# A change to a kernel

A Trainium2 kernel in raw Bass. Each change is traced through the code before it is run; then its result is given, and at the end why.

## The inputs

From the reference program:

~~~python
D_MODEL = 1024
BATCH = 1
SEQ = 256
DEPTH = 1
D_MIX = D_MODEL
N_MIXERS = 4
GROUP_W = D_MIX // N_MIXERS
CONF_KERNEL = 31
CONF_GROUPS = 4
GN_EPS = 1e-5
SCONV_KERNEL = 3
ATT_HEADS = 4
HEAD_DIM = GROUP_W // ATT_HEADS
MOBA_BLOCK = 256
MOBA_TOP_K = 3
Q_BLOCK = 128
LRU_BLOCKS = 4
LRU_BLOCK_W = GROUP_W // LRU_BLOCKS
LRU_CONV = 4
LRU_C = 8.0
D_FF = 4 * D_MODEL
RMS_EPS = 1e-6
CONF_COLS = 2 * GROUP_W
SC_COLS = 3 * GROUP_W
ATT_COLS = 3 * GROUP_W
LRU_COLS = 2 * GROUP_W
IN_COLS = CONF_COLS + SC_COLS + ATT_COLS + LRU_COLS
DEPTH_2 = 2
N_META = 16
N_A_LAYERS = DEPTH_2 // 2
N_B_LAYERS = DEPTH_2 - N_A_LAYERS
POOL_WINDOWS = (2, 4, 8, 16)
POOL_GROUP = D_MODEL // len(POOL_WINDOWS)
SB_HEADS = 16
SB_HEAD_DIM = D_MODEL // SB_HEADS
PEER_HEADS = 8
PEER_N_KEYS = 128
PEER_N_EXPERTS = PEER_N_KEYS * PEER_N_KEYS
PEER_TOPK = 16
PEER_QUERY_DIM = 256
PEER_HALF = PEER_QUERY_DIM // 2
PEER_CHUNK = 16
EPS = 1e-6
_drawn_inputs = setup_inputs
def setup_inputs(seed=0):
    out = dict(first_inputs(seed))
    for name, value in second_inputs(seed + 1).items():
        if name != "x":
            out[name + "_2"] = value
    return out
def setup_inputs(seed=0):
    import zlib
    import numpy as np
    out = dict(_drawn_inputs(seed))
    spreads = {}
    factors = {'conf_dw_b': 2.699,
     'conf_gn_b': 4.446,
     'lru_ba': 8.0,
     'lru_bx': 8.0,
     'norm_mix_2': 6.02,
     'norm_ffn_2': 3.685,
     'kv_norm_2': 6.039,
     'k_norm_2': 8.0,
     'q_norm_2': 8.0}
    for name, (base, spread) in spreads.items():
        noise = np.random.default_rng([zlib.crc32(name.encode()), seed]).standard_normal(out[name].shape)
        drawn = base * np.exp(spread * noise) if base else spread * noise
        out[name] = __import__('jax').numpy.asarray(drawn.astype(out[name].dtype))
    for name, factor in factors.items():
        out[name] = (out[name] * factor).astype(out[name].dtype)
    return out
~~~

## The kernel

This version passes the check below. Parts that the changes do not touch are left out, as marked.

~~~python
import math
from contextlib import ExitStack
import concourse.bass as bass
from concourse import mybir
F32, BF16 = mybir.dt.float32, mybir.dt.bfloat16
I32, U32 = mybir.dt.int32, mybir.dt.uint32
ALU = mybir.AluOpType
ACT = mybir.ActivationFunctionType
X = mybir.AxisListType.X
P = 128
BANK = 512
D = 1024
KD = D // P
T = 256
NT = T // P
META = 16
L = META + T
GW = 256
NC = GW // P
DFF = 4096
CHUNK = 512
FT = CHUNK // P
CONF_K, SC_K, LRU_K = 31, 3, 4
ATT_H, HD = 4, 64
LRU_C = 8.0
EPS, GN_EPS = 1e-6, 1e-5
PH, KEYS, TOPK = 8, 128, 16
EXPERTS = KEYS * KEYS
RING = 8
RING_W = 6
DEEP = 8
NEG = -1.0e30
MASKED = -3.0e38
POOL_GROUPS = 4
V_CONF = 0
V_SC = V_CONF + CONF_K * NC
V_LRUW = V_SC + SC_K * NC
V_DWB = V_LRUW + LRU_K * NC
V_GNG, V_GNB, V_LRUB, V_BA, V_BX, V_LAM = (V_DWB + NC * i for i in range(1, 7))
V_CHAN = V_LAM + NC
G_PREMIX, G_PREMLP, G_MIX0, G_KV, G_MIX1, G_FFN0 = (V_CHAN + KD * i for i in range(6))
V_GAIN = 6 * KD
V_K = V_CHAN + V_GAIN
V_Q = V_K + 1
VECS = V_Q + 1
def program(nc, x, vectors, w_in, lru_wa, lru_wx, w_out, post_mix_g, mlp_w1, mlp_w2, post_mlp_g, meta_tokens, norm_ffn,
            pool_w, pool_scale, w_kv, w_q, w_o, peer_wq, peer_keys, peer_uv, out):
    ctx = ExitStack()
    with ctx:
        def sb(name, shape, dt=F32):
            return ctx.enter_context(nc.sbuf_tensor(name, shape, dt))
        named, count = {}, {}
        def S(name):
            if name not in named:
                named[name] = nc.alloc_semaphore(name=name)
                count[name] = 0
            return named[name]
        def forget(kept):
            gone = [name for name in named if name not in kept]
            nc.clear_and_free_semaphores([named.pop(name) for name in gone])
            for name in gone:
                del count[name]
            nc.all_engine_barrier()
        def step(engine, instruction, signals):
            instruction.then_inc(S(signals), 1)
            count[signals] += 1
            engine.wait_ge(S(signals), count[signals])
        W = 16912
# ... lines 69 to 109 left out
        ps = ctx.enter_context(nc.psum_tensor("ps", [P, 8 * BANK], F32))
        def bank(b, n=1):
            return ps[:, BANK * b:BANK * (b + n)]
        def cut(ap, lo, a, b):
            return ap[:, lo:lo + a * b].rearrange("p (a b) -> p a b", a=a)
        win = [cut(big, 4096 * c, KD, CHUNK) for c in range(5)]
        wout = cut(big, 5 * 4096, KD, D)
# ... lines 117 to 143 left out
        QUADS = 4
        TOK = P // QUADS
        keys_t0 = gb[:, :, :].rearrange("p a (j n) -> p (a j) n", n=KEYS)
        hnt = cut(big, 6144, KD, L)
        pooled = cut(big, 13312, KD, L)
        poolw = cut(big, 4096, 2 * POOL_GROUPS, GW)
        scale_row, ffn0_row = hn[:, 1, :], four_times[:, :, :].rearrange("p k n -> p (k n)")
# ... lines 151 to 153 left out
        band, before = cut(ua, 2048, POOL_GROUPS, P), cut(ua, 2560, POOL_GROUPS, META)
# ... lines 155 to 165 left out
        UP_BANKS = 2
# ... lines 167 to 179 left out
        Z = (META + P, L)
        tanh = [cut(big, W + 10368, 4, z) for z in Z]
        keep = [cut(big, W + 11456, 4, z + 1) for z in Z]
        wt = cut(big, W + 12548, 2, 4 * P)
        q_in = cut(big, W + 12548, KD, P)
        wt_meta = cut(big, W + 13572, 2, 2 * P)
        qt1 = cut(big, W + 10368, 2 * PH, P)
        k_t, q_t = cut(ua, 0, KD, L), cut(ua, KD * L, KD, P)
        v_meta = gb[0:META, 1, :]
        keys_t1 = cut(sc, 0, 2 * PH, KEYS)
        ring_at = [8320, 10368, 12416, 14464, 2048, 0, None, 4096]
        MOVING = 6
        early_slot, late_slot = hn[:, :, :].rearrange("p t d -> p (t d)"), big[:, W + 14336:W + 16384]
        X_TILES = [(P, t, META + P * t) for t in range(NT)]
        META_TILE = (META, NT, 0)
        def normed(t):
            return (ffn0_rows, late_rows)[t]
        def tile_banks(t):
            return bank(2 * t, 2)
        def act_squares(act, rows, t, tag, scratch):
            step(act, nc.scalar.activation(scratch[0:rows], h[0:rows, t, :], ACT.Square,
                                           accum_out=stats[0:rows, t:t + 1]), "act_order")
            act_root_mean(act, rows, t, tag)
        def act_root_mean(act, rows, t, tag):
            step(act, nc.scalar.activation(stats[0:rows, 6 + t:7 + t], stats[0:rows, t:t + 1], ACT.Sqrt, scale=1.0 / D,
                                           bias=eps_col[0:rows]), tag + "_std")
        def act_squares_by_halves(act, t, ready, tag, scratch):
            for half in range(2):
                cols = slice(BANK * half, BANK * (half + 1))
                act.wait_ge(S(ready), half + 1)
                step(act, nc.scalar.activation(scratch[:, cols], h[:, t, cols], ACT.Square,
                                               accum_out=stats[:, (t, 5)[half]:(t, 5)[half] + 1]), "act_order")
                if half == 0:
                    step(act, nc.scalar.activation(stats[:, t:t + 1], stats[:, t:t + 1], ACT.Identity, scale=1.0 / D,
                                                   bias=eps_col[:]), "act_order")
            step(act, nc.scalar.activation(stats[:, 6 + t:7 + t], stats[:, 5:6], ACT.Sqrt, scale=1.0 / D,
                                           bias=stats[:, t:t + 1]), tag + "_std")
        def half_squares(act, t, tag, source, ready):
            for half in range(2):
                ready(half)
                step(act, nc.scalar.activation(squares[:, BANK * half:BANK * (half + 1)], source(half), ACT.Square,
                                               accum_out=stats[:, (t, 5)[half]:(t, 5)[half] + 1]), tag + "_halves")
            act.wait_ge(S(tag + "_bias"), 1)
            step(act, nc.scalar.activation(stats[:, 6 + t:7 + t], stats[:, 5:6], ACT.Sqrt, scale=1.0 / D,
                                           bias=stats[:, t:t + 1]), tag + "_std")
        def dve_inverse_rms(dve, n, rows, t, tag):
            dve.wait_ge(S(tag + "_std"), n + 1)
            step(dve, nc.vector.reciprocal(stats[0:rows, 9 + t:10 + t], stats[0:rows, 6 + t:7 + t]), "dve_order")
        def zero_products(pe, n):
            for _ in range(n):
                nc.tensor.matmul(cut(bank(4), 0, 4, P), zeros[:], zeros[:].unsqueeze(1).broadcast_to([P, 4, P]),
                                 start=True, stop=True)
        def ffn0_transposes(pe, t, j, b):
            for k in range(4 * j, 4 * j + 4):
                last = nc.tensor.transpose(bank(b)[:, P * (k % 4):P * (k % 4 + 1)], normed(t)[:, P * k:P * (k + 1)], ident[:])
            last.then_inc(S("ffn0_t"), 1)
        def ffn0_transposes_out(dve, t, j, b):
            at = first_column(t)
            dve.wait_ge(S("ffn0_t"), 2 * t + j + 1)
            nc.vector.tensor_copy(hnt[:, 4 * j:4 * j + 4, at:at + P], cut(bank(b), 0, 4, P)).then_inc(S("ffn0_t_out"), 1)
        def head_transposes(pe, j):
            pe.wait_ge(S("h1"), j + 1)
            for c in range(4):
                k = 4 * j + c
                last = nc.tensor.transpose(bank(j)[:, TOK * c:TOK * (c + 1)], h[0:TOK, 0, P * k:P * (k + 1)],
                                           ident[0:TOK, 0:TOK])
            last.then_inc(S("head_t"), 1)
        def head_transposes_out(dve, j):
            dve.wait_ge(S("head_t"), j + 1)
            gain = vec[:, G_FFN0 + 4 * j:G_FFN0 + 4 * j + 4].unsqueeze(2).broadcast_to([P, 4, TOK])
            nc.vector.tensor_tensor(head_cols[:, 4 * j:4 * j + 4, :], cut(bank(j), 0, 4, TOK), gain, ALU.mult)\
                .then_inc(S("head_cols_ready"), 1)
        def tile_units(layer, t):
            return [(layer, t, g, half) for g in range(QUADS) for half in range(2)]
        UNITS = tile_units(0, 0) + tile_units(0, 1) + tile_units(1, 0) + tile_units(1, 1)
        L0_UNITS = 16
        META_UNIT = len(UNITS)
        SPLIT, SLOTS = TOPK * L0_UNITS, TOPK * len(UNITS)
        SLOT_MOVES = 7 * TOPK
        def first_column(t):
            return META + P * t
        def opens_group(u):
            return u == 0 or UNITS[u][:3] != UNITS[u - 1][:3]
        def closes_group(u):
            return u + 1 == len(UNITS) or opens_group(u + 1)
        def group_of(u):
            return sum(opens_group(i) for i in range(u + 1)) - 1
        def slots_done(engine, name, n):
            layer = 0 if n <= SPLIT else 1
            engine.wait_ge(S(f"{name}{layer}"), n - SPLIT * layer)
        def pair_row(n):
            if n % RING == MOVING:
                return early_slot if n < SLOT_MOVES else late_slot
            at = ring_at[n % RING]
            return big[:, at:at + 2 * D]
        def loaded(n):
            return S(f"pair{n % RING}_loaded{n // SPLIT}")
        def loads_of(n):
            return 16 * (n % SPLIT // RING + 1)
        rows_x = bank(2, 2)
        def ffn0_norm(dve, t):
            dve.wait_ge(S("ffn0_std"), t + 1)
            step(dve, nc.vector.reciprocal(stats[:, 9 + t:10 + t], stats[:, 6 + t:7 + t]), "ffn0_scale")
            step(dve, nc.vector.scalar_tensor_tensor(normed(t), h[:, t, :], stats[:, 9 + t:10 + t], ffn0_row,
                                                     ALU.mult, ALU.mult), "ffn0_normed")
        def query_bank(u):
            return bank(4 if u < 2 else 4 + u % 2)
        def queries_pe(pe, u):
            _, t, g, half = UNITS[u]
            at = first_column(t) + TOK * g
            if u == 1:
                pe.wait_ge(S("ffn0_t_out"), 2)
            if u == 8:
                pe.wait_ge(S("ffn0_t_out"), 4)
            if u in (1, 2):
                pe.wait_ge(S("q_rows_out"), u)
            elif u == 3:
                pe.wait_ge(S("h1"), 4)
            elif u > 3:
                pe.wait_ge(S("q_rows_out"), u - 1)
            for k in range(KD):
                if u == 0 and k % 4 == 0:
                    pe.wait_ge(S("head_cols_ready"), k // 4 + 1)
                if u == 0 and k == 2:
                    head_transposes(pe, 1)
                if u == 0 and k == 6:
                    pe.wait_ge(S("ffn0_scale"), 1)
                    nc.tensor.matmul(bank(5)[:, 0:1], select[:], stats[:, 9:10], start=True, stop=True)\
                        .then_inc(S("scale_spread"), 1)
                cols_k = head_cols[:, k, :] if u == 0 else hnt[:, k, at:at + TOK]
                for j in range(QUADS):
                    cols = D * half + 256 * j
                    last = nc.tensor.matmul(query_bank(u)[TOK * j:TOK * (j + 1), 0:256], cols_k,
                                            wq_peer[:, k, cols:cols + 256], start=(k == 0), stop=(k == KD - 1))
            last.then_inc(S("q_rows_done"), 1)
        def queries_act(act, u):
            if u == 0:
                act.wait_ge(S("scale_spread"), 1)
                step(act, nc.scalar.activation(head_scale, bank(5)[:, 0:1], ACT.Copy), "act_order")
            act.wait_ge(S("q_rows_done"), u + 1)
            if u >= 2:
                act.wait_ge(S("q_t"), u - 1)
            nc.scalar.activation(q_rows[u % 2], query_bank(u)[:, 0:256], ACT.Copy, scale=head_scale if u == 0 else 1.0)\
                .then_inc(S("q_rows_out"), 1)
        def query_columns_pe(pe, u):
            pe.wait_ge(S("q_rows_out"), u + 1)
            if u >= 1:
                pe.wait_ge(S("q_out"), u)
            for p in range(2):
                last = nc.tensor.transpose(bank(6)[:, P * p:P * (p + 1)], q_rows[u % 2][:, P * p:P * (p + 1)], ident[:])
            last.then_inc(S("q_t"), 1)
        def query_columns_act(act, u):
            act.wait_ge(S("q_t"), u + 1)
            if u >= 2:
                act.wait_ge(S("ffn0_scores_done"), u - 1)
            nc.scalar.activation(q_cols[u % 2], bank(6)[:, 0:256], ACT.Copy).then_inc(S("q_out"), 1)
        def scores0_pe(pe, u):
            half = UNITS[u][3]
            pe.wait_ge(S("q_out"), u + 1)
            if u >= 1:
                pe.wait_ge(S("ffn0_scores_out"), u)
            for j in range(QUADS):
                for p in range(2):
                    last = nc.tensor.matmul(bank(7)[TOK * j:TOK * (j + 1), P * p:P * (p + 1)],
                                            q_cols[u % 2][:, P * p + TOK * j:P * p + TOK * (j + 1)],
                                            keys_t0[:, 2 * (QUADS * half + j) + p, :], start=True, stop=True)
            last.then_inc(S("ffn0_scores_done"), 1)
        def scores0_act(act, u):
            act.wait_ge(S("ffn0_scores_done"), u + 1)
            if u == 0:
                act.wait_ge(S("half_found"), 2)
            nc.scalar.activation(scores[:, u, :], bank(7)[:, 0:256], ACT.Copy).then_inc(S("ffn0_scores_out"), 1)
        FIRST = 2
        def peer_head_pe(pe, other_sums, other_products):
            pe.wait_ge(S("peer_wq0_loaded"), 32)
            queries_pe(pe, 0)
            query_columns_pe(pe, 0)
            pe.wait_ge(S("keys0_loaded"), 16)
            scores0_pe(pe, 0)
            pe.wait_ge(S("ffn0_normed"), 1)
            pe.wait_ge(S("gain1_used"), 2 * NT)
            for half in range(2):
                last = nc.tensor.matmul(bank(2 + half), select[:], ffn0_rows[:, BANK * half:BANK * (half + 1)],
                                        start=True, stop=True)
            last.then_inc(S("rows_ready"), 1)
            for j in range(2):
                ffn0_transposes(pe, 0, j, j)
            zero_products(pe, 12)
            pe.wait_ge(S("ffn0_scores_out"), 1)
            other_sums()
            queries_pe(pe, 1)
            other_products()
            query_columns_pe(pe, 1)
            scores0_pe(pe, 1)
        def peer_head_act(act):
            act_squares_by_halves(act, 0, "h1", "ffn0", ua[:, 0:D])
            queries_act(act, 0)
            query_columns_act(act, 0)
            act.wait_ge(S("x2"), 3)
            act_squares(act, P, 1, "pool", ua[:, 0:D])
            scores0_act(act, 0)
            queries_act(act, 1)
            query_columns_act(act, 1)
            scores0_act(act, 1)
        def late_units(x):
            def unit(at):
                u = at if at < 8 else at - 1
                return u if FIRST <= u < L0_UNITS and at != 8 else None
            return [unit(FIRST + x - back) for back in (2, 1, 0)]
        def late_queries_pe(pe, x):
            if x in (5, 6):
                pe.wait_ge(S("ffn0_normed"), 2)
                if x == 6:
                    pe.wait_ge(S("ffn0_t_out"), 3)
                ffn0_transposes(pe, 1, x - 5, 1)
            for piece, u in zip((scores0_pe, query_columns_pe, queries_pe), late_units(x)):
                if u is not None:
                    piece(pe, u)
        def late_queries_act(act, x):
            for piece, u in zip((scores0_act, query_columns_act, queries_act), late_units(x)):
                if u is not None:
                    piece(act, u)
        META_SCORES = 16
        def score_slot(u):
            return u if u < L0_UNITS else META_SCORES if u == META_UNIT else PH + u % PH
        def scores_ready(dve, u):
            if u == META_UNIT:
                return
            if u < L0_UNITS:
                dve.wait_ge(S("ffn0_scores_out"), u + 1)
            else:
                _, t, _, half = UNITS[u]
                dve.wait_ge(S("f_scores_out"), 2 * t + half + 1)
        HALF = TOPK // 2
        def first_experts(dve):
            v = nc.vector
            dve.wait_ge(S("ffn0_scores_done"), 1)
            for half in range(2):
                own = bank(7)[:, P * half:P * (half + 1)]
                v.max(half_v[:, half, 0:HALF], own)
                dve.drain()
                v.max_index(half_i[:, half, 0:HALF], half_v[:, half, 0:HALF], own).then_inc(S("half_found"), 1)
                dve.drain()
                if half == 0:
                    v.tensor_scalar(half_f[:, 0, 0:HALF], half_i[:, 0, 0:HALF], KEYS, None, ALU.mult)
            v.tensor_scalar(expert[:, 0, 0:1], half_i[:, 1, 0:1], half_f[:, 0, 0:1], None, ALU.add)\
                .then_inc(S("first_experts_ready"), 1)
            v.tensor_copy(half_f[:, 1, 0:HALF], half_i[:, 1, 0:HALF])
            square = [P, HALF, HALF]
            sums = work[:, 2, 0:HALF * HALF]
            v.tensor_tensor(sums.rearrange("p (i j) -> p i j", i=HALF), half_v[:, 0, 0:HALF].unsqueeze(2).broadcast_to(square),
                            half_v[:, 1, 0:HALF].unsqueeze(1).broadcast_to(square), ALU.add)
            dve.drain()
            v.max(best[:, 0, 0:HALF], sums)
            dve.drain()
            v.max_index(best_at[:, 0:HALF], best[:, 0, 0:HALF], sums)
            dve.drain()
            winners_to_experts(dve, 0, 0, HALF, HALF)
            v.tensor_tensor(expert[:, 0, 1:HALF], picked[:, 0, 1:HALF], picked[:, 1, 1:HALF], ALU.add)\
                .then_inc(S("first_experts_ready"), 1)
            dve.drain()
        def winners_to_experts(dve, u, lo, hi, side):
            v = nc.vector
            n, bits = hi - lo, int(math.log2(side))
            v.tensor_scalar(ints[:, 0, lo:hi], best_at[:, lo:hi].bitcast(I32), bits, None, ALU.logical_shift_right)
            v.tensor_scalar(ints[:, 1, lo:hi], best_at[:, lo:hi].bitcast(I32), side - 1, None, ALU.bitwise_and)
            dve.drain()
            v.tensor_copy(pos_f[:, :, lo:hi], ints[:, :, lo:hi])
            dve.drain()
            for w in range(2):
                is_at = work[:, w, 0:n * side].rearrange("p (i j) -> p i j", i=n)
                v.tensor_tensor(is_at, pos_f[:, w, lo:hi].unsqueeze(2).broadcast_to([P, n, side]),
                                iota16[:, 0:side].unsqueeze(1).broadcast_to([P, n, side]), ALU.is_equal)
            dve.drain()
            for w in range(2):
                is_at = work[:, w, 0:n * side].rearrange("p (i j) -> p i j", i=n)
                v.tensor_tensor(is_at, is_at, half_f[:, w, 0:side].unsqueeze(1).broadcast_to([P, n, side]), ALU.mult)
            dve.drain()
            for w in range(2):
                is_at = work[:, w, 0:n * side].rearrange("p (i j) -> p i j", i=n)
                v.tensor_reduce(picked[:, w, lo:hi], is_at, X, ALU.add)
            dve.drain()
        def route(dve, u, stage):
            v = nc.vector
            meta = u == META_UNIT
            at, layer = (0, 0) if meta else (u % DEEP, UNITS[u][0])
            row = 2.0 if meta else 1.0
            w0, w1, w2 = (work[:, i, :] for i in range(3))
            square = [P, TOPK, TOPK]
            def done(instruction):
                dve.drain()
            def top16(values, index, source, rest):
                if u > 0 or stage == 2:
                    done(v.max(values[:, 0:8], source))
                    done(v.max_index(index[:, 0:8], values[:, 0:8], source))
                done(v.match_replace(rest, values[:, 0:8], source, MASKED))
                done(v.max(values[:, 8:16], rest))
                done(v.max_index(index[:, 8:16], values[:, 8:16], rest))
            if stage < 2:
                if stage == 0 and u > 0:
# ... lines 480 to 490 left out
            if stage == 3:
                v.tensor_scalar(neg_best[:, at:at + 1], best[:, at, 0:1], -1.0, None, ALU.mult)\
                    .then_inc(S("meta_best_ready" if meta else "best_ready"), 1)
                if u == 0:
                    winners_to_experts(dve, u, HALF, TOPK, TOPK)
                    v.tensor_tensor(expert[:, 0, HALF:], picked[:, 0, HALF:], picked[:, 1, HALF:], ALU.add)\
                        .then_inc(S("experts_ready"), 1)
                    return
                v.tensor_scalar(ints[:, 0, :], best_at[:].bitcast(I32), 4, None, ALU.logical_shift_right)
                done(v.tensor_scalar(ints[:, 1, :], best_at[:].bitcast(I32), TOPK - 1, None, ALU.bitwise_and))
# ... lines 501 to 508 left out
                if meta:
                    done(v.tensor_tensor(expert[:, 0, :], picked[:, 0, :], picked[:, 1, :], ALU.add))
                    done(v.tensor_scalar(picked[:, 0, :], picked[:, 0, :], 1.0, None, ALU.add))
                    done(v.tensor_tensor(expert[:, 1, :], picked[:, 0, :], picked[:, 1, :], ALU.add)
                         .then_inc(S("first_experts_ready"), 1))
                    return
                if u >= DEEP:
                    slots_done(dve, "v_used", TOPK * (u - DEEP + 1))
                done(v.tensor_tensor(expert[:, at, :], picked[:, 0, :], picked[:, 1, :], ALU.add)
                     .then_inc(S("experts_ready"), 1))
        EARLY = {(0, 0): (1, (0, 1)), (0, 1): (1, (2, 3)), (0, 2): (2, (0,)), (0, 3): (2, (1,)), (1, 0): (2, (2,)),
                 (1, 1): (2, (3,)), (1, 2): (3, (0, 1)), (1, 3): (3, (2,)), (2, 0): (3, (3,)), (2, 1): (4, (0, 1)),
                 (2, 2): (4, (2,)), (2, 3): (4, (3,))}
        LATE = {(4, 0): (6, (0, 1)), (4, 1): (6, (2,)), (4, 2): (6, (3,)), (4, 3): (7, (0,)), (5, 0): (7, (1,)), (5, 1): (7, (2,)),
# ... lines 523 to 532 left out
        def routes_at(dve, s, j):
            placed_by_hand = {u for u, _ in EARLY.values()} | {u for u, _ in LATE.values()}
            regular = (j,) if s + 2 < len(UNITS) and s + 2 not in placed_by_hand else ()
            u, stages = EARLY.get((s, j)) or LATE.get((s, j)) or (s + 2, regular)
            for stage in stages:
                route(dve, u, stage)
        def meta_gpsimd(pool):
            rows = peer_uv.rearrange("l e (w d) -> (l e w) d", w=2)
            for n in range(2 * TOPK):
                if n == 0:
                    pool.wait_ge(S("first_experts_ready"), 1)
                if n >= RING:
                    pool.wait_ge(S("meta_row_used"), n - RING + 1)
                nc.gpsimd.indirect_dma_start(
                    out=meta_ring[n % RING], out_offset=None, in_=rows,
                    in_offset=bass.IndirectOffsetOnAxis(ap=expert[:, n // TOPK, n % TOPK:n % TOPK + 1], axis=0))\
                    .then_inc(S(f"meta_row{n % RING}_loaded"), 16)
        def peer_gpsimd(pool):
            rows = peer_uv.rearrange("l e d -> (l e) d")
            for n in range(SLOTS):
                if n < 2:
                    pool.wait_ge(S("first_experts_ready"), n + 2)
                elif n == HALF or n % TOPK == 0:
                    pool.wait_ge(S("experts_ready"), n // TOPK + 1)
                if n == 2:
# ... lines 558 to 572 left out
        def unit_rows(pe, u):
            pe.wait_ge(S("columns_repeated"), group_of(u))
            slots_done(pe, "dots_done", TOPK * u)
            for k in range(KD):
                last = nc.tensor.transpose(bank(2 + k // 4)[:, P * (k % 4):P * (k % 4 + 1)], four_times[:, k, :], ident[:])
            last.then_inc(S("rows_ready"), 1)
        def repeat_columns(act, u):
            _, t, g, _ = UNITS[u]
            at = first_column(t) + TOK * g
            act.wait_ge(S("rows_ready"), group_of(u))
            act.wait_ge(S("ffn0_t_out"), 4)
            nc.scalar.activation(four_times[:, :, :].rearrange("p k (j n) -> p k j n", n=TOK),
                                 hnt[:, :, at:at + TOK].unsqueeze(2).broadcast_to([P, KD, QUADS, TOK]), ACT.Copy)\
                .then_inc(S("columns_repeated"), 1)
        def slot_value(pe, n):
            u, k = n // TOPK, n % TOPK
            group = group_of(u)
            acc = bank(group % 2)
            opens, closes = opens_group(u), closes_group(u)
            if k == 0 and opens and group >= 2:
                pe.wait_ge(S("tile_out"), group - 1)
            slots_done(pe, "weights_ready", n + 1)
            for half in range(2):
                r = 2 * TOK * (k % 2) + TOK * half
                last = nc.tensor.matmul(acc[r:r + TOK, :], placed[:, n % RING, :],
                                        pair_row(n)[:, D + BANK * half:D + BANK * (half + 1)],
                                        start=(opens and k < 2), stop=(closes and k >= TOPK - 2))
            last.then_inc(S(f"v_used{UNITS[u][0]}"), 1)
        def dots_of(dve, u, ks):
            if ks[0] == 0 and opens_group(u):
                dve.wait_ge(S("rows_ready"), group_of(u) + 1)
            for k in ks:
                n = TOPK * u + k
                row = pair_row(n)[:, 0:D]
                dve.wait_ge(loaded(n), loads_of(n))
                nc.vector.tensor_tensor_reduce(out=row, in0=row, in1=rows_x, scale=1.0, scalar=0.0,
                                               op0=ALU.mult, op1=ALU.add, accum_out=dots[:, u % 2, k:k + 1])\
                    .then_inc(S(f"dots_done{UNITS[u][0]}"), 1)
        def gates_exp(act, u):
            at = u % DEEP
            act.wait_ge(S("best_ready"), u + 1)
            nc.scalar.activation(gate[:, at, :], best[:, at, :], ACT.Exp, bias=neg_best[:, at:at + 1],
                                 accum_out=gate_sum[:, at:at + 1]).then_inc(S("gates_exp"), 1)
        def gates_of(dve, u):
            v = nc.vector
            at = u % DEEP
            dve.wait_ge(S("gates_exp"), u + 1)
            v.reciprocal(gate_sum[:, at:at + 1], gate_sum[:, at:at + 1])
            dve.drain()
            v.tensor_scalar(gate[:, at, :], gate[:, at, :], gate_sum[:, at:at + 1], None, ALU.mult)\
                .then_inc(S("gates_ready"), 1)
            if u >= 2:
                slots_done(dve, "weights_ready", TOPK * (u - 1))
        def slot_weight(act, n):
            a = nc.scalar
            u, k = n // TOPK, n % TOPK
            to = placed[:, n % RING, :]
            slots_done(act, "dots_done", n + 1)
            if n >= RING:
                slots_done(act, "v_used", n - RING + 1)
            a.activation(to, sel32[:], ACT.Gelu, scale=dots[:, u % 2, k:k + 1])
            if k == 0:
                act.wait_ge(S("gates_ready"), u + 1)
            act.drain()
            a.activation(to, to, ACT.Copy, scale=gate[:, u % DEEP, k:k + 1]).then_inc(S(f"weights_ready{UNITS[u][0]}"), 1)
        def add_group(dve, u):
            v = nc.vector
            _, t, g, _ = UNITS[u]
            group = group_of(u)
            for par in range(2):
                slots_done(dve, "v_used", TOPK * (u + 1) - 1 + par)
                for half in range(2):
                    r = 2 * TOK * par + TOK * half
                    to = h[TOK * g:TOK * (g + 1), t, BANK * half:BANK * (half + 1)]
                    last = v.tensor_tensor(to, to, bank(group % 2)[r:r + TOK, :], ALU.add)
                dve.drain()
            last.then_inc(S("tile_out"), 1)
        def peer_vector(dve, other_norm, other_pooled, other_added):
            first_experts(dve)
            other_norm()
            for j in range(2):
                ffn0_transposes_out(dve, 0, j, j)
            scores_ready(dve, 0)
            route(dve, 0, 0)
            other_pooled()
            for stage in range(1, 4):
                route(dve, 0, stage)
            gates_of(dve, 0)
            units = len(UNITS)
            for s in range(units):
                for j in range(4):
                    ahead = j == 0 and s > 0 and opens_group(s)
                    if ahead:
                        routes_at(dve, s, j)
                    dots_of(dve, s, range(4 * j, 4 * j + 4))
                    if j == 1 and s >= 1 and closes_group(s - 1):
                        add_group(dve, s - 1)
                    if not ahead:
                        routes_at(dve, s, j)
                    if (s, j) == (0, 0):
                        other_added()
                    if (s, j) == (1, 0):
                        ffn0_norm(dve, 1)
                    if s == 1 and j in (1, 2):
                        ffn0_transposes_out(dve, 1, j - 1, 1)
                    for t in range(NT):
                        attend_dve(dve, t, 4 * s + j - ATTEND[t])
                    if j == 3 and s + 1 < units:
                        gates_of(dve, s + 1)
            add_group(dve, units - 1)
        def peer_scalar(act):
            units = len(UNITS)
            gates_exp(act, 0)
            for s in range(units):
                for j in range(4):
                    x = 4 * s + j
                    for q in range(4):
                        slot_weight(act, 4 * x + q)
                        if q == 1:
                            late_queries_act(act, x)
                            for t in range(NT):
                                attend_act(act, t, x - ATTEND[t])
                        if q == 3:
                            for t in range(NT):
                                attend_y_act(act, t, x - ATTEND[t])
                        if (s, j, q) == (0, 3, 0):
                            act.wait_ge(S("h1"), 4)
                            act_squares(act, P, 1, "ffn0", ua[:, 0:D])
                        if (j, q) == (3, 0) and s + 1 < units:
                            gates_exp(act, s + 1)
                        if (j, q) == (2, 2) and s + 1 < units and opens_group(s + 1):
                            repeat_columns(act, s + 1)
        def peer_tensor(pe):
            units = len(UNITS)
            for s in range(units):
                for j in range(4):
                    x = 4 * s + j
                    late_queries_pe(pe, x)
                    for q in range(4):
                        for t in range(NT):
                            for piece in ((0, 1), (2, 3), (4,), ())[q]:
                                attend_pe(pe, t, x - ATTEND[t], piece)
                        if (j, q) == (3, 3) and s + 1 < units and opens_group(s + 1):
                            unit_rows(pe, s + 1)
                        slot_value(pe, 4 * x + q)
                        if s + 1 == units and j >= 2 and (j, q) != (3, 3):
                            zero_products(pe, 4)
        ATTEND = (34, 66)
        AT_Q, AT_QT = 2, 5
        AT_K, AT_KT, AT_V = 4, 7, 6
        AT_LOOP = (9, 8)
        AFTER = 4
        CHUNKS = 48
        ONE = {"a_normed": 2, "a_t": 2, "a_inputs": 5, "a_raw": 2, "a_sums": 2, "a_roots": 2, "a_scaled": 2, "a_qt": 2,
               "a_q_out": 2, "a_kt": 3, "a_k_out": 3, "a_v_out": 1, "a_z": KD, "a_keep": KD, "a_w": KD, "a_wt": KD,
               "a_wt_out": KD, "a_pv": KD, "a_y_out": KD, "f_h3": 1, "f_normed": 1, "f_t": 1, "f_t_out": 2, "f_rows": 2,
               "f_q_t": 2, "f_q_out": 2, "f_scores": 2, "f_scores_out": 2}
        C_Q, C_K, C_V, C_O, C_P = 0, 8, 16, 24, 32
        def share(at, i):
            return range(4 * (i - at), 4 * (i - at) + 4) if 0 <= i - at < 2 else range(0)
        def attend_tiles(t):
            return [X_TILES[0], META_TILE] if t == 0 else [X_TILES[1]]
        def product_done(engine, t, chunk):
            engine.wait_ge(S("w_used"), CHUNKS * t + chunk + KD)
        def product(pe, t, chunk, k, src, b, meta_bank=None):
            m = nc.tensor
            c = CHUNKS * t + chunk + k
            pe.wait_ge(S(f"w{c % RING_W}_loaded"), 16 * (c // RING_W + 1))
            w = ring_w[c % RING_W]
            for half in range(2):
                last = m.matmul(bank(b + half), src, w[:, BANK * half:BANK * (half + 1)],
                                start=(k == 0), stop=(k == KD - 1))
            if meta_bank is not None:
                for half in range(2):
                    last = m.matmul(bank(meta_bank)[TOK * half:TOK * (half + 1), :], kv_in[0][:, k, 0:TOK],
                                    w[:, BANK * half:BANK * (half + 1)], start=(k == 0), stop=(k == KD - 1))
            last.then_inc(S("w_used"), 1)
        def attend_pe(pe, t, i, q):
            m = nc.tensor
            z_at = Z[t]
            x_in = kv_in[t][:, :, META:META + P] if t == 0 else kv_in[t]
            loop = i - AT_LOOP[t]
            if i == 1 and q == 0:
                if t == 0:
                    pe.wait_ge(S("ffn0_scores_out"), L0_UNITS)
                else:
                    pe.wait_ge(S("f_scores_out"), 2)
                pe.wait_ge(S("a_normed"), ONE["a_normed"] * t + 1)
                for k in range(KD):
                    last = m.transpose(bank(6 + k // 4)[:, P * (k % 4):P * (k % 4 + 1)],
                                       rows_n[:, P * k:P * (k + 1)], ident[:])
                last.then_inc(S("a_t"), 1)
                if t == 0:
                    pe.wait_ge(S("a_normed"), 2)
                    for k in range(KD):
                        last = m.transpose(bank(4)[:, META * k:META * (k + 1)], rows_m[:, P * k:P * (k + 1)],
                                           ident[0:META, 0:META])
                    last.then_inc(S("a_t"), 1)
            if i == AT_Q and q == 0:
                pe.wait_ge(S("a_inputs"), ONE["a_inputs"] * t + 3 - t)
            for k in share(AT_Q, i)[q:q + 1]:
                product(pe, t, C_Q, k, q_in[:, k, :], 4)
            if i == AT_K and q == 0:
                pe.wait_ge(S("a_inputs"), ONE["a_inputs"] * t + 5 - t)
            if i == AT_K and t == 0 and q == 0:
                pe.wait_ge(S("a_raw"), 1)
            for k in share(AT_K, i)[q:q + 1]:
                product(pe, t, C_K, k, x_in[:, k, :], 6, 4 if t == 0 else None)
            if AT_QT <= i < AT_QT + 2 and q == 0:
                j = i - AT_QT
                if j == 0:
                    pe.wait_ge(S("a_raw"), ONE["a_raw"] * t + 1)
                    pe.wait_ge(S("a_scaled"), ONE["a_scaled"] * t + 1)
                else:
                    pe.wait_ge(S("a_q_out"), ONE["a_q_out"] * t + 1)
                for c in range(4):
                    last = m.transpose(bank(5)[:, P * c:P * (c + 1)], rows_n[:, P * (4 * j + c):P * (4 * j + c + 1)],
                                       ident[:])
                last.then_inc(S("a_qt"), 1)
            if i == AT_V and q == 0:
                pe.wait_ge(S("a_raw"), ONE["a_raw"] * t + 2)
            for k in share(AT_V, i)[q:q + 1]:
                product(pe, t, C_V, k, x_in[:, k, :], 6, 4 if t == 0 else None)
            if AT_KT <= i < AT_KT + 3 - t and q == 0:
                attend_keys_pe(pe, t, i - AT_KT)
            def scores_z(n):
                if n == 0:
                    pe.wait_ge(S("a_k_out"), ONE["a_k_out"] * t + 2)
                    pe.wait_ge(S("a_q_out"), ONE["a_q_out"] * t + 2)
                    pe.wait_ge(S("a_v_out"), ONE["a_v_out"] * t + 1)
                if n == 6 and t == 0:
                    pe.wait_ge(S("a_k_out"), 3)
                if n:
                    pe.wait_ge(S("a_keep"), ONE["a_keep"] * t + n)
                if n > 2:
                    pe.wait_ge(S("a_y_out"), ONE["a_y_out"] * t + n - 2)
                for e in range(2):
                    r = HD * e
                    last = m.matmul(bank(4 + e)[:, 0:z_at], q_t[r:r + HD, n, :], k_t[r:r + HD, n, 0:z_at],
                                    start=True, stop=True)
                last.then_inc(S("a_z"), 1)
            def transpose_weights(n):
                pe.wait_ge(S("a_w"), ONE["a_w"] * t + n + 1)
                if n:
                    pe.wait_ge(S("a_wt_out"), ONE["a_wt_out"] * t + n)
                for e in range(2):
                    w = tanh[t][:, 2 * (n % 2) + e, :]
                    m.transpose(bank(6 + e)[0:META, 2 * P:3 * P], w[:, 0:META], ident[:])
                    for c in range(t + 1):
                        last = m.transpose(bank(6 + e)[:, P * c:P * (c + 1)], w[:, META + P * c:META + P * (c + 1)], ident[:])
                last.then_inc(S("a_wt"), 1)
# ... lines 824 to 884 left out
        def attend_keys_pe(pe, t, j):
# ... lines 886 to 889 left out
            if t == 1:
# ... lines 891 to 893 left out
                last.then_inc(S("a_kt"), 1)
                return
            if j == 0:
                for c in range(4):
# ... lines 898 to 977 left out
            def weights_out(n):
                act.wait_ge(S("a_wt"), ONE["a_wt"] * t + n + 1)
                if n >= 2:
                    act.wait_ge(S("a_pv"), ONE["a_pv"] * t + n - 1)
                width = 2 * P * (t + 1)
                both = cut(bank(6, 2), 0, 2, BANK)
                a.activation(wt_meta[0:META, n % 2, :].rearrange("p (e n) -> p e n", e=2), both[0:META, :, 2 * P:3 * P],
                             ACT.Copy, scale=0.5)
                a.activation(wt[:, n % 2, 0:width].rearrange("p (e n) -> p e n", e=2), both[:, :, 0:P * (t + 1)], ACT.Copy,
                             scale=0.5).then_inc(S("a_wt_out"), 1)
# ... lines 988 to 1023 left out
        def attend_y_act(act, t, i):
            n = i - AT_LOOP[t] - 2
            if 0 <= n < KD:
                act.wait_ge(S("a_pv"), ONE["a_pv"] * t + n + 1)
                nc.scalar.activation(att_y[:, n, :], bank(4 + n % 2)[:, 3 * P:4 * P], ACT.Copy).then_inc(S("a_y_out"), 1)
        def attend_input(dve, to, gains, j):
            gain = vec[:, gains + 4 * j:gains + 4 * j + 4].unsqueeze(2).broadcast_to([P, 4, P])
            step(dve, nc.vector.tensor_tensor(to[:, 4 * j:4 * j + 4, :], cut(bank(6 + j), 0, 4, P), gain, ALU.mult), "a_inputs")
# ... lines 1032 to 1148 left out
                def const(instruction):
                    step(pool, instruction, "constants_ready")
# ... lines 1151 to 1186 left out
                def copied(done, to, b):
                    act.wait_ge(S("u_done"), done)
                    step(act, a.activation(to, cut(bank(b), 0, NC, T), ACT.Copy), "u_out")
# ... lines 1190 to 1232 left out
                def chain(instruction):
                    step(dve, instruction, "dve_order")
                def x_norm(t):
                    dve_inverse_rms(dve, t, P, t, "x")
                    step(dve, v.tensor_scalar(hn[:, t, :], h[:, t, :], stats[:, 9 + t:10 + t], None, ALU.mult), "x_normed")
# ... lines 1238 to 1354 left out
                def zero_products(b, n):
                    for _ in range(n):
                        m.matmul(cut(bank(b), 0, 4, P), zeros[:], zeros[:].unsqueeze(1).broadcast_to([P, 4, P]),
                                 start=True, stop=True)
                def x_transposes(t):
                    pe.wait_ge(S("x_normed"), t + 1)
                    for k in range(KD):
                        last = m.transpose(bank(2 * t + k // 4)[:, P * (k % 4):P * (k % 4 + 1)],
                                           hn[:, t, P * k:P * (k + 1)], ident[:])
                    last.then_inc(S("x_t"), 1)
# ... lines 1365 to 1377 left out
                def project(pair, b):
                    chunk, at = pair // 2, (pair % 2) * 2
                    pe.wait_ge(S(f"w_in{chunk}_loaded"), 16)
                    for c in range(NC):
                        for k in range(KD):
                            last = m.matmul(bank(b)[:, T * c:T * (c + 1)],
                                            win[chunk][:, k, P * (at + c):P * (at + c + 1)],
                                            ht[:, k, :], start=(k == 0), stop=(k == KD - 1))
                    last.then_inc(S("u_done"), 1)
# ... lines 1387 to 1436 left out
                def x1_transposes(t):
                    pe.wait_ge(S("x1_normed"), t + 1)
                    for k in range(KD):
                        last = m.transpose(bank((6, 0)[t] + k // 4)[:, P * (k % 4):P * (k % 4 + 1)],
                                           x1n[t][:, P * k:P * (k + 1)], ident[:])
                    last.then_inc(S("x1_t"), 1)
# ... lines 1443 to 1463 left out
        MIXED = (0, 1), (1, 5)
        CHUNKS_MLP, STEPS_MLP = DFF // CHUNK, DFF // P
        AWAKE, HELD = 4, 2
        with nc.Block() as block:
# ... lines 1468 to 1521 left out
                def band_step(instruction):
                    step(pool, instruction, "bands_ready")
                def band_tables(tables):
                    for i in range(POOL_GROUPS):
                        w = 2 ** (i + 1)
                        for to, cols, own, apart in tables:
                            band_step(g.memset(to[:, i, :], 1.0 / w))
                            if own:
                                band_step(g.affine_select(out=to[:, i, :], in_=to[:, i, :], compare_op=ALU.is_ge, fill=0.0,
                                                          base=0, pattern=[[1, cols]], channel_multiplier=-1))
                            band_step(g.affine_select(out=to[:, i, :], in_=to[:, i, :], compare_op=ALU.is_ge, fill=0.0,
                                                      base=w - 1 - apart, pattern=[[-1, cols]], channel_multiplier=1))
# ... lines 1534 to 1594 left out
            def _(dve):
# ... lines 1596 to 1611 left out
                def pool_norm(n, rows, t, to):
                    dve_inverse_rms(dve, n, rows, t, "pool")
                    step(dve, v.tensor_scalar(to, h[0:rows, t, :], stats[0:rows, 9 + t:10 + t], None, ALU.mult), "pool_normed")
                def gained(t, half):
                    cols = slice(BANK * half, BANK * (half + 1))
                    step(dve, v.tensor_tensor(y_gained[t][:, cols], bank(2 * t + half), gb[:, 1, cols], ALU.mult), "gain1_used")
                def half_bias(t, tag):
                    dve.wait_ge(S(tag + "_halves"), 1)
                    v.tensor_scalar(stats[:, t:t + 1], stats[:, t:t + 1], 1.0 / D, EPS, ALU.mult, ALU.add)                        .then_inc(S(tag + "_bias"), 1)
                def added(t, parts):
                    dve_inverse_rms(dve, t, P, t, "m")
                    n = D // parts
                    for i in range(parts):
                        cols = slice(n * i, n * (i + 1))
                        step(dve, v.scalar_tensor_tensor(h[:, t, cols], y_gained[t][:, cols], stats[:, 9 + t:10 + t],
                                                         h[:, t, cols], ALU.mult, ALU.add), "x2")
                def pooled_out(t, j):
                    dve.wait_ge(S("pool_done"), 2 * t + j + 1)
                    at = first_column(t)
                    gain = vec[:, G_MIX0 + 4 * j:G_MIX0 + 4 * j + 4].unsqueeze(2).broadcast_to([P, 4, P])
                    to = pooled1[:, 4 * j:4 * j + 4, :] if t else pooled[:, 4 * j:4 * j + 4, at:at + P]
                    v.tensor_tensor(to, cut(bank(6 + j), 0, 4, P), gain, ALU.mult).then_inc(S("pooled"), 1)
                def add_mixed(t, half):
                    cols = slice(BANK * half, BANK * (half + 1))
                    dve.wait_ge(S("mixed"), 2 * t + half + 1)
                    step(dve, v.tensor_tensor(h[:, t, cols], h[:, t, cols], bank(MIXED[t][half]), ALU.add), "h1")
# ... lines 1638 to 1725 left out
                def other_pooled():
                    for j in range(2):
                        pooled_out(1, j)
                def other_added():
                    for half in range(2):
                        add_mixed(1, half)
                peer_vector(dve, lambda: pool_norm(2, P, 1, late_rows), other_pooled, other_added)
            @block.tensor
            def _(pe):
                m = nc.tensor
                def seed(b, start):
                    return m.matmul(cut(bank(b), 0, 4, P), zeros[:], zeros[:].unsqueeze(1).broadcast_to([P, 4, P]),
                                    start=start, stop=not start)
                pe.wait_ge(S("h2_t"), 4)
                def up(q):
                    c = q // FT
                    if q % FT == 0:
                        pe.wait_ge(S(f"w1_{c % 2}_loaded"), 16 * (c // 2 + 1))
                    if q >= UP_BANKS:
                        pe.wait_ge(S("up_bank_free"), q + 1 - UP_BANKS)
                    first = P if c == 0 else 0
                    for k in range(KD):
                        last = m.matmul(bank(4 + q % UP_BANKS)[:, first:T], w1b[c % 2][:, k, P * (q % FT):P * (q % FT + 1)],
                                        h2t[:, k, first:T], start=(k == 0), stop=(k == KD - 1))
                    last.then_inc(S("up_done"), 1)
                def down(q, tiles, halves=(0, 1)):
                    c = q // FT
                    if q % FT == 0:
                        pe.wait_ge(S(f"w2_{c % 2}_loaded"), 16 * (c // 2 + 1))
                    pe.wait_ge(S("hidden_ready"), q + 1)
                    for t in tiles:
                        for half in halves:
                            last = m.matmul(bank(2 * t + half), act2[:, q % FT, P * t:P * (t + 1)],
                                            w2b[c % 2][:, q % FT, BANK * half:BANK * (half + 1)],
                                            start=(q == 0), stop=(q == STEPS_MLP - 1))
                    return last
                def meta_pe(q):
                    if q == 1:
# ... lines 1764 to 1823 left out
                def pool_meta():
                    for k in range(KD):
                        to = bank(6 + k // 4)[:, P * (k % 4):P * (k % 4) + META]
                        m.matmul(to, hnm[:, P * k:P * (k + 1)], meta_before[:, k // 2, :], start=False, stop=False)
# ... lines 1828 to 1840 left out
                def pool_products(t, groups):
                    at = first_column(t)
                    for g in groups:
                        pe.wait_ge(S("pooled"), 2 * t + g // 2 + 1)
                        for k in range(2):
                            src = pooled1[:, 2 * g + k, :] if t else pooled[:, 2 * g + k, at:at + P]
                            last = m.matmul(bank(MIXED[t][g // 2])[:, GW * (g % 2):GW * (g % 2 + 1)], src,
                                            poolw[:, 2 * g + k, :], start=(k == 0), stop=(k == 1))
                        if g % 2 == 1:
                            last.then_inc(S("mixed"), 1)
                def other_sums():
                    pe.wait_ge(S("pool_normed"), 3)
                    pool_sums(1)
                def other_products():
                    pool_products(1, range(POOL_GROUPS))
                for q in range(STEPS_MLP - HELD, STEPS_MLP - 1):
# ... lines 1857 to 1869 left out
                pool_products(0, (3,))
                peer_head_pe(pe, other_sums, other_products)
                peer_tensor(pe)
_VECTORS = ["conf_dw_w", "sconv_w", "lru_conv_w", "conf_dw_b", "conf_gn_g", "conf_gn_b", "lru_conv_b", "lru_ba", "lru_bx",
            "lru_lam", "pre_mix_g", "pre_mlp_g", "norm_mix_2", "kv_norm_2", "norm_mix_2", "norm_ffn_2", "k_norm_2", "q_norm_2"]
_INS = ["x", "vectors", "w_in", "lru_wa", "lru_wx", "w_out", "post_mix_g", "mlp_w1", "mlp_w2", "post_mlp_g", "meta_tokens_2",
        "norm_ffn_2", "pool_w_2", "pool_scale_2", "w_kv_2", "w_q_2", "w_o_2", "peer_wq_2", "peer_keys_2", "peer_uv_2"]
def kernel(**inputs):
# ... lines 1878 to 1882 left out
    for name in _INS:
        if name == "vectors":
            rows = [np.asarray(inputs[v]) for v in _VECTORS]
            rows[12], rows[14], rows[15] = rows[12][0:1], rows[14][1:2], rows[15][0:1]
            a = np.concatenate([np.tile(v.reshape(-1), P // HD) if v.size == HD else v.reshape(-1) for v in rows]).reshape(VECS, P)
        elif name == "peer_uv_2":
            a = np.concatenate([np.asarray(inputs["peer_u_2"]), np.asarray(inputs["peer_v_2"])], axis=2)
        else:
# ... lines 1891 to 1895 left out
        args.append(nc.dram_tensor(f"in_{name}", a.shape, mybir.dt.from_np(a.dtype), kind="ExternalInput").ap())
    args.append(nc.dram_tensor("out", (1, T, D), F32, kind="ExternalOutput").ap())
    program(nc, *args)
    return run_bass_kernel_spmd(nc, [arrays], core_ids=[0]).results[0]["out"]
~~~

## The check

Each version is built for the chip and then run in the instruction-level simulator with its race detector on. The run must end, and the outputs must be finite and agree with the reference within bounds. A version can fail by a data race, a semaphore race, a deadlock, NaN or inf, wrong values, a read of memory that it has not written, or a refusal by the build. The simulator fills memory that was never written with NaN and refuses most reads of bytes that still belong to an earlier tile.

## Change 1, to the kernel above

~~~diff
--- before.py
+++ after.py
@@ -283,7 +283,7 @@
             step(dve, nc.vector.scalar_tensor_tensor(normed(t), h[:, t, :], stats[:, 9 + t:10 + t], ffn0_row,
                                                      ALU.mult, ALU.mult), "ffn0_normed")
         def query_bank(u):
-            return bank(4 if u < 2 else 4 + u % 2)
+            return bank(4 if u < 4 else 4 + u % 2)
         def queries_pe(pe, u):
             _, t, g, half = UNITS[u]
             at = first_column(t) + TOK * g
@@ -291,11 +291,11 @@
                 pe.wait_ge(S("ffn0_t_out"), 2)
             if u == 8:
                 pe.wait_ge(S("ffn0_t_out"), 4)
-            if u in (1, 2):
+            if 1 <= u <= 4:
                 pe.wait_ge(S("q_rows_out"), u)
-            elif u == 3:
+            if u == 5:
                 pe.wait_ge(S("h1"), 4)
-            elif u > 3:
+            if u > 4:
                 pe.wait_ge(S("q_rows_out"), u - 1)
             for k in range(KD):
                 if u == 0 and k % 4 == 0:
@@ -368,9 +368,10 @@
             pe.wait_ge(S("ffn0_scores_out"), 1)
             other_sums()
             queries_pe(pe, 1)
-            other_products()
+            pe.wait_ge(S("pooled"), 4)
             query_columns_pe(pe, 1)
             scores0_pe(pe, 1)
+            other_products()
         def peer_head_act(act):
             act_squares_by_halves(act, 0, "h1", "ffn0", ua[:, 0:D])
             queries_act(act, 0)
@@ -688,8 +689,9 @@
                     x = 4 * s + j
                     for q in range(4):
                         slot_weight(act, 4 * x + q)
+                        if q == (1 if x else 3):
+                            late_queries_act(act, x)
                         if q == 1:
-                            late_queries_act(act, x)
                             for t in range(NT):
                                 attend_act(act, t, x - ATTEND[t])
                         if q == 3:
@@ -707,7 +709,8 @@
             for s in range(units):
                 for j in range(4):
                     x = 4 * s + j
-                    late_queries_pe(pe, x)
+                    if x:
+                        late_queries_pe(pe, x)
                     for q in range(4):
                         for t in range(NT):
                             for piece in ((0, 1), (2, 3), (4,), ())[q]:
@@ -715,6 +718,8 @@
                         if (j, q) == (3, 3) and s + 1 < units and opens_group(s + 1):
                             unit_rows(pe, s + 1)
                         slot_value(pe, 4 * x + q)
+                        if (x, q) == (0, 3):
+                            late_queries_pe(pe, x)
                         if s + 1 == units and j >= 2 and (j, q) != (3, 3):
                             zero_products(pe, 4)
         ATTEND = (34, 66)
~~~

### Trace

1. The diff, in order.
 - `query_bank`: units 0 to 3 use PSUM bank 4; from 4 on, parity picks bank 4 or 5. Formerly units 0 and 1 only, with unit 3 already in bank 5.
 - `queries_pe` waits: `q_rows_out >= u` for u = 1..4; `h1 >= 4` moves from u = 3 to u = 5; `q_rows_out >= u - 1` for u > 4.
 - `peer_head_pe`: `other_products()` (banks 1 and 5, `mixed`) moves behind `scores0_pe(pe, 1)`; a `pooled >= 4` wait takes its place.
 - `peer_scalar`: at x = 0 the late queries run after q = 3 instead of q = 1.
 - `peer_tensor`: at x = 0 the late queries run after `slot_value(pe, 3)` instead of before slot 0.

2. Is bank 4 overwritten before ScalarE has copied it? The copy of unit u is `nc.scalar.activation(q_rows[u % 2], query_bank(u)[:, 0:256], ...)`, incrementing `q_rows_out` to u + 1.
 - u = 1 waits for 1, so unit 0 is out; u = 2 waits for 2; u = 3 waits for 3; u = 4 waits for 4, so unit 3 is out. Each previous holder of bank 4 is u - 1.
 - u = 5 takes bank 5 and needs no predecessor there among the queries. u = 6 takes bank 4, last held by u = 4, and waits for 5: unit 4 is out. u = 7 takes bank 5, last held by 5, and waits for 6. u = 15 waits for 14: unit 13 is out.
 The reader uses the same `query_bank`, so both sides agree on the bank. No overlap remains.

3. Is bank 5 free for unit 5? `MIXED[1]` is (1, 5): `other_products` writes bank 5, and `add_mixed(1, 1)` reads it on VectorE with `step(..., "h1")`. The count reaches 4 on that second half, and unit 5 waits for it. Units 2, 3 and 4 do not write bank 5, so losing the wait at unit 3 exposes nothing there. The other early user, `bank(5)[:, 0:1]` for `scale_spread`, is copied by ScalarE before `q_rows_out` becomes 1, which PE waits for before unit 1 and hence before `other_products`. Closed by `if u == 5`.

4. Did the old `h1` wait also guard bank 1? `ffn0_transposes(pe, 1, x - 5, 1)` writes bank 1 at x = 5 and 6. It waits `ffn0_normed >= 2`, and VectorE makes that in `ffn0_norm(dve, 1)`, behind `other_added()` in its own stream, with each `step` waited on. Slots of group 1 reach bank 1 only at x = 8. Still ordered.

5. Do the columns and scores of unit 1 hit banks 6 and 7 while `pooled_out` reads them? `pool_sums` is partly left out, but `pooled_out(1, j)` reads `bank(6 + j)` and increments `pooled`, to 3 and 4 for tile 1. The new `pe.wait_ge(S("pooled"), 4)` stands before `query_columns_pe(pe, 1)`, which writes bank 6, and `scores0_pe(pe, 1)`, which writes bank 7. Formerly the waits in `pool_products` (2·1 + g//2 + 1 = 3, 4) gave this; the explicit line replaces them at the same strength.

6. Can that wait hang? VectorE reaches `other_pooled()` after `first_experts`, `other_norm`, the transposes out, `scores_ready(dve, 0)` and `route(dve, 0, 0)`. These want `ffn0_scores_done` 1, `pool_std`, `ffn0_t` 2 and `ffn0_scores_out` 1, all signalled before PE gets here; `pool_done` comes from `other_sums()`, also earlier. `queries_act(1)` wants `q_rows_done` 2, issued just before the wait. No cycle.

7. Does moving `other_products` later starve or race with a consumer? Its matmuls write bank 1, whose transpose was read out by VectorE (`ffn0_t_out >= 2`, waited in unit 1), and bank 5 as in step 3. Their `mixed` increments come before `peer_tensor`, and `add_mixed(1, ...)` waits 3 and 4 at VectorE's (0, 0). VectorE there first does dots 0 to 3 and route stages 0 and 1 of unit 1, needing `ffn0_scores_out` 2, supplied by the head. PE needs nothing from these before issuing the products.

8. What may now write the operands of the moved products? `poolw` is `big` floats 4096 to 6144, and `ring_at[7]` is 4096, so slot 7 loads over it. The guard for early slots lies in the left-out part of `peer_gpsimd`, and where `pooled1` lies is also unprinted. A guard on `mixed` or `h1` would follow the move; one on a unit 1 query count would not. This stays unknown and is not counted as a finding.

9. Does x = 0 deadlock now? `late_units(0)` yields only unit 2 for queries. PE: `slot_value` 0 to 3, then `queries_pe(2)`, wanting `q_rows_out` 2 from the head. ScalarE: `slot_weight` 0 to 3, then `queries_act(2)`, wanting `q_rows_done` 3 and `q_t` 1. Slot 3 on PE wants weights 4, which ScalarE issues before its wait. Had ScalarE stayed at q = 1 it would have waited for unit 2 before weights 2 and 3; `if q == (1 if x else 3)` avoids that.

10. x = 1: PE runs columns of 2 (wants `q_rows_out` 3, `q_out` 2) and queries of 3 (wants 3), before slot 4. `queries_act(2)` gave 3 at x = 0. ScalarE after weight 5 does columns 2 and rows 3.
 x = 2: PE does scores 2 (`q_out` 3), columns 3 (`q_rows_out` 4) and queries 4 (now 4, formerly 3). ScalarE gives 4 at x = 1 after weight 5, which has no `v_used` wait since 5 < 8. Weights 8 and 9 want `v_used` 1 and 2, long met. VectorE's (0, 2) route wants scores 3, after its dots 8 to 11 are issued, so weight 9 is not held by it.
 x = 3: unit 5 wants `h1` 4, made in VectorE's (0, 0) pass, before dots 4; nothing there waits on PE beyond the head. The last late step, x = 16, is scores of unit 15 (15 = unit(16)), unaltered in both streams.

11. Buffer reuse: `q_rows[0]` for unit 2 waits `q_t >= 1`; `q_rows[1]` for unit 3 waits 2; `q_cols[0]` waits `ffn0_scores_done >= 1`. The semaphores keep one producer each, in one stream, so no wait can be met by another's increment. No operand shape changes.

12. Forecast: no fault is found in the printed lines. The riskiest new access is the unit 1 column transpose into bank 6 ahead of the products, closed by `pe.wait_ge(S("pooled"), 4)`; next is unit 5 in bank 5, closed by `h1 >= 4`. The Trainium skill's PSUM page says colliding engines on one bank and quadrant raise an error, and both places are ordered by semaphores. The remaining doubt is the unseen guard of ring slot 7. A pass is expected.

Verdict before the run: it passes the check (chance of passing: 80 in 100).

### Result

The version passed the check. It also gave the right result on a Trainium2 chip.

## Why change 1 passed

A near version failed with a data race:

~~~text
PsumBankConflict: PSUM bank conflict (core 0): PE WRITE(ps) and the earlier DVE READ(ps) both use PSUM bank 6, partitions 0-31, and nothing orders them: the earlier instruction is DVE instruction #323 and engine PE is only synchronized with DVE instructions through #319.
Prior Instruction I-7296 : DVE TensorTensor wait:S[pool_done]>=3 out=[dt.float32@ua_set+2752:[[4608, 128], [1, 512]]] in=[dt.float32@ps_set+3072:[[4096, 128], [1, 512]], dt.float32@vectors_set+106:[[140, 128], [1, 4], [0, 128]]] op=AluOpType.mult  update:S[pooled]++1
[cut]
~~~

From that version to this one:

~~~diff
--- before.py
+++ after.py
@@ -369,4 +369,5 @@
             other_sums()
             queries_pe(pe, 1)
+            pe.wait_ge(S("pooled"), 4)
             query_columns_pe(pe, 1)
             scores0_pe(pe, 1)
~~~

The weak place is the move of `other_products()` behind `scores0_pe(pe, 1)`. VectorE's `pooled_out(1, j)` reads `bank(6 + j)`. In the earlier order `pool_products(1, ...)` waited `pooled` up to 3 and 4 before PE reached `query_columns_pe(pe, 1)`, which transposes into `bank(6)`, and `scores0_pe(pe, 1)`, which writes `bank(7)`. With the products moved, those waits come too late. The added `pe.wait_ge(S("pooled"), 4)` restores the order: 4 means that both `pooled_out(1, 0)` and `pooled_out(1, 1)` are done.

The near version differs only by that line. Its message names I-7296, a DVE TensorTensor waiting `S[pool_done]>=3` and reading `ps_set+3072`, which is 6 × 512, so bank 6. This is `pooled_out(1, 0)`: 2·1 + 0 + 1 = 3. The writer is cut from the message; it is likely the transpose in `query_columns_pe(pe, 1)`. PE is synchronized with DVE only through #319, while the read is #323. The printed part of the message does not show the matching pair on bank 7.

The deciding rule is in the message and in the Trainium skill's PSUM page: two engines on one bank and quadrant need an order between them. The wait cannot hang, because `other_sums()` is issued before it and nothing VectorE needs to reach `pooled_out` comes after it on PE.

The trace in hindsight. Step 5 decided it: it asked whether unit 1's columns and scores meet `pooled_out` in banks 6 and 7, and closed that with the added wait at 3 and 4 recounted. Step 6 closed the hang that this wait might bring. 

Step 8 rested on the left-out part of `peer_gpsimd`: `poolw` and ring slot 7 both span 4096 to 6144. The race detector reported nothing, so in the simulated run that load was ordered after the moved products; the guarding line itself is still unprinted. Step 5 also leaned on `pool_sums`, whose definition is not printed at all, and step 6 on the unprinted stage 0 of `route`; the run finished, which settles the hang.

To carry over. When a block is moved later on one queue, list the waits inside it that also protected the writes it used to precede, and check that each bank those writes take is again ordered behind its reader, as `pooled >= 4` does here for banks 6 and 7.
